# A change to a kernel

A Trainium2 kernel in raw Bass. Each change is traced through the code before it is run; then its result is given, and at the end why.

## The inputs

From the reference program:

~~~python
D_MODEL = 1024
BATCH = 1
SEQ = 512
DEPTH = 1
GRID_W = 64
CTX_LEN = 256
DA_HEADS = 4
DA_HEAD_DIM = 64
DA_V_DIM = 2 * DA_HEAD_DIM
DA_WIDTH = DA_HEADS * DA_V_DIM
HG_HEADS = 4
HG_HEAD_DIM = 128
HG_WIDTH = HG_HEADS * HG_HEAD_DIM
MIX_WIDTH = DA_WIDTH + HG_WIDTH
IN_WIDTH = 3 * DA_WIDTH + 5 * HG_WIDTH
SPLITS = (DA_WIDTH, 2 * DA_WIDTH, 3 * DA_WIDTH, 3 * DA_WIDTH + HG_WIDTH,
          3 * DA_WIDTH + 2 * HG_WIDTH, 3 * DA_WIDTH + 3 * HG_WIDTH, 3 * DA_WIDTH + 4 * HG_WIDTH)
CTX_KV_END = 3 * DA_WIDTH + 3 * HG_WIDTH
CTX_SPLITS = (DA_WIDTH, 2 * DA_WIDTH, 2 * DA_WIDTH + HG_WIDTH, 2 * DA_WIDTH + 2 * HG_WIDTH)
CHUNK = 64
Q_BLOCK = 128
N_EXPERTS = 16
CAPACITY_FACTOR = 2
EXPERT_FF = 1024
ROPE_THETA = 10000.0
NORM_EPS = 1e-6
N_MIXERS = 3
N_LAYERS_A = len(range(0, DEPTH, N_MIXERS))
N_LAYERS_B = len(range(1, DEPTH, N_MIXERS))
N_LAYERS_C = len(range(2, DEPTH, N_MIXERS))
RMS_EPS = 1e-6
D_FF = 4 * D_MODEL
CONV_W = 4
GDN_DK = 128
GDN_DV = 128
def setup_inputs(seed=0):
    out = dict(first_inputs(seed))
    for name, value in second_inputs(seed + 1).items():
        if name != "x":
            out[name + "_2"] = value
    return out
def setup_inputs(seed=0):
    import zlib
    import numpy as np
    out = dict(_drawn_inputs(seed))
    spreads = {}
    factors = {'norm_post_ffn': 3.047,
     'norm_mix_g_2': 3.326,
     'norm_mlp_g_2': 11.962,
     'gdn_o_norm_g_2': 18.12,
     'final_norm_g_2': 7.689}
    for name, (base, spread) in spreads.items():
        noise = np.random.default_rng([zlib.crc32(name.encode()), seed]).standard_normal(out[name].shape)
        drawn = base * np.exp(spread * noise) if base else spread * noise
        out[name] = jnp.asarray(drawn.astype(out[name].dtype))
    for name, factor in factors.items():
        out[name] = (out[name] * factor).astype(out[name].dtype)
    return out
~~~

## The kernel

This version passes the check below. Parts that the changes do not touch are left out, as marked.

~~~python
import math
import numpy as np
import concourse.bass as bass
import concourse.mybir as mybir
F32 = mybir.dt.float32
F32R = mybir.dt.float32r
U8 = mybir.dt.uint8
ALU = mybir.AluOpType
ACT = mybir.ActivationFunctionType
BF16 = mybir.dt.bfloat16
FLOOR = -32768.0
AX = mybir.AxisListType
P = 128
D = 1024
KD = D // P
T = 512
TC = 256
TT = T // P
# ... lines 19 to 21 left out
COLS = 512
# ... lines 23 to 27 left out
EXPERTS = 16
# ... lines 29 to 31 left out
GH = 8
CONV_W = 4
LEVELS = [1, 2, 4, 8, 16, 32, 64]
KB = 1024
# ... lines 36 to 42 left out
def shape_constants():
    i = np.arange(P)
    ident = np.eye(P, dtype=np.float32)
# ... lines 46 to 52 left out
    after = (i[:, None] > i[None, :]).astype(np.float32)
# ... lines 54 to 61 left out
    table = np.concatenate([ident, rot, upto, after, np.cos(ang), np.sin(ang), slot, slot_col], axis=1)
# ... lines 63 to 67 left out
    low = np.stack([m.T for m in masks], axis=1).astype(np.float32)
# ... lines 69 to 75 left out
class Shared:
    pass
TABLE = 4 * P + 2 * T + CAP + 1
def allocate(nc):
    base = (nc.sbuf_base + 31) // 32 * 32
    def place(name, shape, at, dtype=F32):
        return nc.alloc_sbuf_tensor_at(name, shape, dtype, offset=base + at)
    m = Shared()
    m.ring = place("ring", [P, RING, KD, COLS], 0)
    m.table = place("table", [P, TABLE], 64 * KB)
    m.ident = m.table[:, 0:P]
    m.rot = m.table[:, P:2 * P]
    m.upto = m.table[:, 2 * P:3 * P]
    m.after = m.table[:, 3 * P:4 * P]
# ... lines 90 to 102 left out
    m.a1 = place("a1", [P, KD, 2], at)
    m.a2 = place("a2", [P, KD], at + 64)
    m.ones = place("ones", [P, P], at + 96)
    at += 96 + 512
    m.silu_c = place("silu_c", [P, KD, 32], at)
    at += KD * 32 * 4
    gates = at
    m.gate1 = place("gate1", [P, D], at)
    m.gate2 = place("gate2", [P, D], at + 4 * KB)
    at += 8 * KB
    m.eps = place("eps", [P, 1], at)
# ... lines 114 to 129 stand in the diff
    def cut(w, n, r=0):
        return w[r * D:(r + 1) * D, n * COLS:(n + 1) * COLS].rearrange("(k p) n -> p k n", p=P)
    if s < S_REST:
        return cut(I["w_in"][0], IN_ORDER[s - S_IN])
    if s < S_OUT:
        return I["w_ada"][0, P * (s - S_REST):P * (s - S_REST + 1), 2 * D:6 * D]
    if s < S_EXP:
        return cut(I["w_out"][0], s - S_OUT)
# ... lines 138 to 161 left out
def stream(eng, m, I, first, last, freed=None):
    for s in range(first, last):
        if freed is not None and slab_before(s) is not None:
            eng.wait_ge(*freed(slab_before(s)))
        eng.dma_start(slab_tile(m, s), slab_source(I, s)).then_inc(m.slab_loaded[slot_of(s)], 16)
def slab_wait(eng, m, s):
    eng.wait_ge(m.slab_loaded[slot_of(s)], 16 * loads_of(s))
# ... lines 169 to 178 left out
        mm = pe.matmul(out, x, y, start=(start and i == 0), stop=(stop and i == 2))
    return mm
def keep_busy(pe, m, b, n):
    for _ in range(n):
# ... lines 183 to 207 left out
        mm = pe.matmul(m.bank[:, b, 4 * n:4 * n + 4], rows[:, n * P:(n + 1) * P], m.fold[:, :], start=True, stop=True)
# ... lines 209 to 236 left out
    bank = m.bank
# ... lines 238 to 260 left out
        def _(sp):
            sp.dma_start(m.table[:, 0:4 * P], I["k_table"][:, 0:4 * P]).then_inc(table_in, 16)
            for t in range(CT, AT):
                sp.dma_start(x[:, t, :], I["x"][0, (t - CT) * P:(t - CT + 1) * P, :]).then_inc(x_in[t], 16)
            for t in range(CT):
                sp.dma_start(x[:, t, :], I["ctx"][0, t * P:(t + 1) * P, :]).then_inc(x_in[t], 16)
            load_features(sp, m, I, 0, 0, m.ada_in[0][0])
            load_quarter(sp, m, I, 0)
            load_features(sp, m, I, 0, 1, m.ada_in[0][1])
            load_quarter(sp, m, I, 1)
            sp.dma_start(m.table[:, 4 * P:TABLE], I["k_table"][:, 4 * P:TABLE]).then_inc(table_rest_in, 16)
            sp.wait_ge(lat_turned, KD)
            sp.wait_ge(ctx_turned, KD // 2)
            for h in range(2):
                load_features(sp, m, I, 1, h, m.ada_in[1][h])
        @block.gpsimd
        def _(pool):
            pool.memset(m.eps[:, :], EPS).then_inc(consts_set, 1)
            pool.memset(m.ones[:, :], 1.0).then_inc(consts_set, 1)
            pool.memset(sc[:, :, :], 0.0).then_inc(silu_zero, 1)
# ... lines 281 to 414 left out
    p.turned, p.by_cos, p.by_sin, p.rotated = m.sem("rot_turned"), m.sem("rot_by_cos"), m.sem("rot_by_sin"), m.sem("rotated")
# ... lines 416 to 445 left out
        s, i, by_rows, _ = quarters[q]
# ... lines 447 to 456 left out
        s, i, by_rows, _ = quarters[q]
# ... lines 458 to 485 left out
    p.before, p.completes, p.used, p.by_act, p.by_dve, p.emptied = before, completes, used, by_act, by_dve, emptied
# ... lines 487 to 489 left out
def project_in(nc, m, I):
    bank = m.bank
# ... lines 492 to 499 left out
    full = 2 * len(LEVELS) * P
# ... lines 501 to 509 left out
    with nc.Block() as block:
        @block.sync
        def _(sp):
            for i in range(2, 4):
                load_quarter(sp, m, I, i)
            stream(sp, m, I, S_IN + 1, S_IN + 2)
            for n, name in enumerate(("q1", "k1", "q2", "k2")):
                sp.dma_start(lv[:, n, :], I["da_lambda_" + name].partition_broadcast(P)).then_inc(lam_in, 16)
            sp.wait_ge(rows_ready, 1)
            sp.dma_start(wide_masks[:, :], I["k_masks"]).then_inc(masks_in, 16)
            stream(sp, m, I, S_IN + 2, S_IN + 5, lambda s: (w_lo, 4 * (s - S_IN + 1)))
# ... lines 521 to 561 left out
        def _(pool):
            pool.wait_ge(masks_in, 16)
            pool.tensor_copy(m.masks[:, :, :].rearrange("p n q -> p (n q)"), wide_masks[:, 0:full])
            pool.tensor_copy(m.near_masks[:, :, :].rearrange("p n q -> p (n q)"), wide_masks[:, full:]).then_inc(p.masks_cast, 1)
            for u in p.turns[:-1]:
                p.turn_cos(pool, u)
        @block.scalar
        def _(act):
            for k in range(KD):
# ... lines 571 to 575 left out
                act.activation(m.hT[:, k, ctx], m.hT[:, k, ctx], ACT.Identity,
                               scale=m.a1[:, k, 1:2], bias=m.mod[:, k, 1:2]).then_inc(c_mod, 1)
# ... lines 578 to 647 left out
def attention(nc, m, I):
    bank, q, k, v, out = m.bank, m.proj["qT"], m.proj["kT"], m.proj["v"], m.mix_da
# ... lines 650 to 654 left out
    N = len(units)
# ... lines 656 to 659 left out
    st = m.arena("softmax_stats", [P, 5, N, 2], 96)
# ... lines 661 to 669 left out
    turned = m.sem("diff_turned")
# ... lines 671 to 690 left out
        def _(sp):
            stream(sp, m, I, S_IN + 5, S_REST + 2, lambda s: (w_lo, 4 * (s - S_IN + 1)))
        @block.gpsimd
        def _(pool):
            p.turn_cos(pool, p.turns[-1])
# ... lines 696 to 887 left out
def recurrence(nc, m, I):
    bank, q, hv = m.bank, m.proj["hqT"], m.proj["hv"]
    z = (m.proj["zf"], m.proj["zb"])
    kl, qr, S = m.kl, m.qr, m.states
# ... lines 892 to 922 left out
    def cut(h):
# ... lines 924 to 935 left out
    with nc.Block() as block:
        @block.sync
        def _(sp):
            sp.wait_ge(bias_set, 2)
            for g in range(8):
                at = (2 * D + g * COLS)
                q = 32 * (g % 4)
                sp.dma_start(bias[q:q + 1, g // 4, :], I["b_ada"][0:1, at:at + COLS]).then_inc(bias_in, 16)
            for g, name, at in ((0, "norm_post_mix", 0), (1, "norm_post_mix", COLS), (6, "norm_post_ffn", 0), (7, "norm_post_ffn", COLS)):
                q = 32 * (g % 4)
                sp.dma_start(norm[q:q + 1, g // 4, :], I[name][0:1, at:at + COLS]).then_inc(bias_in, 16)
            stream(sp, m, I, S_REST + 2, S_REST + 4, lambda s: (rest_done, s - S_REST + 1))
            sp.dma_start(m.mix_norm_w[:, 0:1], I["da_subln"].rearrange("o p -> p o")).then_inc(weights_in, 16)
            sp.dma_start(m.mix_norm_w[:, 1:2], I["hg_norm"].rearrange("o p -> p o")).then_inc(weights_in, 16)
            stream(sp, m, I, S_REST + 4, S_EXP, lambda s: (rest_done, s - S_REST + 1))
            sp.wait_ge(bias_in, 12 * 16)
            sp.wait_ge(weights_in, 32)
        @block.gpsimd
        def _(pool):
            pool.memset(bias[:, :, :], 0.0).then_inc(bias_set, 1)
            pool.memset(norm[:, :, :], 1.0).then_inc(bias_set, 1)
        @block.vector
        def _(dve):
# ... lines 959 to 1004 left out
            for n, (d, j) in enumerate(gains):
# ... lines 1006 to 1013 left out
                for h in range(H):
                    at = h * AT + orders[d][j]
                    ins = dve.scalar_tensor_tensor(out=S[d][:, j, cut(h)], in0=S[d][:, j - 1, cut(h)], scalar=total(d, nL)[:, at:at + 1],
# ... lines 1017 to 1107 left out
def norm_steps(m, tag, x, xn, st, gate=None, gated=None, weight=None, quarters=False):
    bank = m.bank
    n = Shared()
    n.ready, n.squared, n.rooted, n.inverse, n.gated, n.added = [
        m.sem(f"{tag}_{s}") for s in ("ready", "squared", "rooted", "inverse", "gated", "added")]
    n.summed = m.sem(f"{tag}_summed")
    n.squared2, n.rooted2, n.inverse2, n.scaled, n.scaled_act, n.turned = [
        m.sem(f"{tag}_{s}") for s in ("squared2", "rooted2", "inverse2", "scaled", "scaled_act", "turned")]
    def total(t):
        return bank[:, 2 * t:2 * t + 2, :].rearrange("p a n -> p (a n)")
    def part(t, i):
# ... lines 1119 to 1125 left out
    def act_first(act, t):
# ... lines 1127 to 1130 left out
        act.activation(st[:, 3, t:t + 1], st[:, 2, t:t + 1], ACT.Sqrt, bias=m.eps[:, :], scale=1.0 / D).then_inc(n.rooted, 1)
    def act_root(act, t):
        act.wait_ge(n.added, t + 1)
        act.activation(xn[:, t, :], x[:, t, :], ACT.Square, accum_out=st[:, 5, t:t + 1]).then_inc(n.squared2, 1)
        act.wait_ge(n.squared2, t + 1)
        act.activation(st[:, 6, t:t + 1], st[:, 5, t:t + 1], ACT.Sqrt, bias=m.eps[:, :], scale=1.0 / D).then_inc(n.rooted2, 1)
    def act_scale(act, t):
        src, dst = part(t, 1)
        act.wait_ge(n.inverse2, t + 1)
        act.activation(dst, src, ACT.Copy, scale=st[:, 7, t:t + 1]).then_inc(n.scaled_act, 1)
# ... lines 1141 to 1144 left out
    def dve_gate(dve, t):
        for i in range(2):
            dve.wait_ge(n.squared, 2 * t + i + 1)
            if i:
                dve.tensor_tensor(st[:, 2, t:t + 1], st[:, 0, t:t + 1], st[:, 1, t:t + 1], ALU.add).then_inc(n.summed, 1)
            dve.tensor_tensor(gated(t)[:, cols(i)], bank[:, 2 * t + i, :], gate[:, cols(i)], ALU.mult).then_inc(n.gated, 1)
    def dve_add(dve, t):
# ... lines 1152 to 1156 left out
        dve.reciprocal(st[:, 4, t:t + 1], st[:, 3, t:t + 1]).then_inc(n.inverse, 1)
        dve.wait_ge(n.inverse, t + 1)
        dve.wait_ge(n.gated, 2 * t + 2)
        dve.scalar_tensor_tensor(out=x[:, t, :], in0=gated(t), scalar=st[:, 4, t:t + 1], in1=x[:, t, :],
                                 op0=ALU.mult, op1=ALU.add).then_inc(n.added, 1)
    def dve_second(dve, t):
        dve.wait_ge(n.rooted2, t + 1)
        dve.reciprocal(st[:, 7, t:t + 1], st[:, 6, t:t + 1]).then_inc(n.inverse2, 1)
        dve.wait_ge(n.inverse2, t + 1)
        if weight is None:
            src, dst = part(t, 0)
            dve.tensor_scalar(dst, src, st[:, 7, t:t + 1], None, ALU.mult).then_inc(n.scaled, 1)
        else:
            dve.scalar_tensor_tensor(out=xn[:, t, :], in0=x[:, t, :], scalar=st[:, 7, t:t + 1], in1=weight[:, :],
                                     op0=ALU.mult, op1=ALU.mult).then_inc(n.scaled, 1)
    def turn(pe, t):
        if weight is None:
            pe.wait_ge(n.added, t + 1)
        else:
            pe.wait_ge(n.scaled, t + 1)
        for k in range(KD):
            if weight is None:
                src = x[:, t, :].rearrange("p (r q j) -> p r j q", r=2, j=4)[:, k // 4, k % 4, :]
            else:
                src = xn[:, t, k * P:(k + 1) * P]
            mm = pe.transpose(bank[:, 2 * t + k // 4, (k % 4) * P:(k % 4 + 1) * P], src, m.ident)
            if k % 4 == 3:
                mm.then_inc(n.turned, 1)
# ... lines 1185 to 1190 stand in the diff
    n.hi_out, n.lo_out = m.sem(f"{tag}_hi_out"), m.sem(f"{tag}_lo_out")
    def place(p, t, i):
        return p[:, 4 * i:4 * i + 4, t * P:(t + 1) * P]
    def source(t, i):
        return bank[:, 2 * t + i, :].rearrange("p (k n) -> p k n", n=P)
    def act_hi(act, t):
        for i in range(2):
            act.wait_ge(turned, 2 * t + i + 1)
            act.activation(place(parts[0], t, i), source(t, i), ACT.Copy).then_inc(n.hi_out, 1)
    def dve_lo(dve, t):
        for i in range(2):
            dve.wait_ge(n.hi_out, 2 * t + i + 1)
            dve.tensor_tensor(place(parts[1], t, i), source(t, i), place(parts[0], t, i), ALU.subtract).then_inc(n.lo_out, 1)
# ... lines 1204 to 1208 left out
        mm = product3(pe, m.bank[:, u, cols], (w[0][:, k, :], w[1][:, k, :]), (h[0][:, k, cols], h[1][:, k, cols]),
                      k == 0, k == KD - 1)
    return mm
def mix_and_project(nc, m, I):
    bank, hv, hg, da = m.bank, m.proj["hv"], m.proj["hg"], m.mix_da
# ... lines 1214 to 1221 left out
    o_ready, squared, summed, rooted, inverse, gated_out, da_scaled = [
        m.sem(f"mix_{n}") for n in ("o_ready", "squared", "summed", "rooted", "inverse", "gated", "da_scaled")]
# ... lines 1224 to 1236 left out
    fold = m.arena("fold_groups", [P, EXPERTS], 102.5)
    partial = m.arena("logit_parts", [P, 2, P], 103)
    zeroed, fold_ready, parts_ready, parts_out = [m.sem(f"router_{n}") for n in ("zeroed", "fold", "parts", "parts_out")]
# ... lines 1240 to 1245 stand in the diff
    shifted = m.arena("router_shift", [P, KD, EXPERTS], 118)
    shift_sum = m.arena("router_shift_sum", [P, EXPERTS], 118.5)
    bias = m.arena("router_bias", [P, EXPERTS], 118.625)
    lg = m.logits = m.arena("logits", [P, TT, EXPERTS], 81)
    def heads(v):
        return v.rearrange("p (h v) -> p h v", v=P)
    def weight(half, g):
# ... lines 1253 to 1257 left out
    with nc.Block() as block:
        @block.sync
        def _(sp):
            sp.dma_start(m.vecs[:, V_PREFFN:V_PREFFN + KD].rearrange("p (r j) -> p r j", r=2),
                         I["norm_pre_ffn"][0, :].rearrange("(r p j) -> p r j", r=2, j=4)).then_inc(quarter_in, 16)
            sp.dma_start(m.x[:, :, :], I["x"][0].rearrange("(t p) d -> p t d", p=P)).then_inc(x_in, 16)
            sp.wait_ge(zeroed, 1)
            for r in range(2):
                sp.dma_start(m.w_router[:, 4 * r:4 * r + 4, 0:EXPERTS],
                             I["w_router"][0].rearrange("(r p j) e -> r p j e", r=2, j=4)[r]).then_inc(m.router_in, 16)
            sp.wait_ge(gated_out, TT)
            stream(sp, m, I, S_EXP + 5, S_EXP + 6)
            sp.wait_ge(n.ready, 2 * TT - 1)
            stream(sp, m, I, S_EXP + 4, S_EXP + 5)
            stream(sp, m, I, S_EXP + 1, S_EXP + 2)
            sp.wait_ge(n.ready, 2 * TT)
            stream(sp, m, I, S_EXP, S_EXP + 1)
            stream(sp, m, I, S_EXP + 2, S_EXP + 4)
        @block.gpsimd
        def _(pool):
            pool.memset(m.w_router[:, :, :], 0.0).then_inc(zeroed, 1)
        @block.tensor
        def _(pe):
# ... lines 1281 to 1327 left out
            for c in range(TT):
                lat = slice(c * P, (c + 1) * P)
                for h in range(HEADS):
                    cut = slice(h * P, (h + 1) * P)
# ... lines 1332 to 1372 left out
        def _(act):
            def leading(half, g):
                if g == 0:
                    slab_wait(act, m, S_OUT + half)
                act.activation(w_hi[half][:, 4 * g:4 * g + 4, :], weight(half, g), ACT.Copy,
                               scale=m.mix_w[:, 4 * g:4 * g + 1]).then_inc(w_hi_out, 1)
# ... lines 1379 to 1385 left out
            def take(t):
                act.wait_ge(n.turned, 2 * t + 1)
# ... lines 1388 to 1392 left out
            act.activation(sd[:, TT, :], m.da_ss[:, :, :].rearrange("p t h -> p (t h)"), ACT.Sqrt, bias=m.eps[:, :],
                           scale=1.0 / P).then_inc(da_rooted, 1)
# ... lines 1395 to 1399 left out
            def root(c):
                act.wait_ge(summed, c + 1)
                act.activation(sd[:, c, 0:HEADS], ss[:, c, :], ACT.Sqrt, bias=m.eps[:, :], scale=1.0 / P).then_inc(rooted, 1)
# ... lines 1403 to 1416 left out
            gate_rows(0, m.gate1[:, :])
            for t in range(TT):
                if t + 1 < TT:
                    mix_leading(t + 1)
                if t == 0:
# ... lines 1422 to 1437 stand in the diff
                dve.wait_ge(w_hi_out, 2 * half + g + 1)
                dve.scalar_tensor_tensor(out=weight_lo(half)[:, 4 * g:4 * g + 4, :], in0=weight(half, g), scalar=m.mix_w[:, 4 * g:4 * g + 1],
                                         in1=w_hi[half][:, 4 * g:4 * g + 4, :], op0=ALU.mult, op1=ALU.subtract).then_inc(w_lo_out, 1)
            def mix_rest(t):
                for i in range(2):
                    dve.wait_ge(mix_hi, 2 * t + i + 1)
                    dve.tensor_tensor(a_lo[:, t % 2, 4 * i:4 * i + 4, :], turned_half(t, i), m.mixT[:, 4 * i:4 * i + 4, t * P:(t + 1) * P],
                                      ALU.subtract).then_inc(mix_lo, 1)
            def take(t):
                dve.wait_ge(n.turned, 2 * t + 2)
                dve.tensor_copy(m.h2T[:, 4:8, t * P:(t + 1) * P],
                                bank[:, 2 * t + 1, :].rearrange("p (k n) -> p k n", n=P)).then_inc(h_dve, 1)
            def scale_router():
# ... lines 1451 to 1456 left out
                dve.tensor_tensor(w_in, w_in, m.a2[:, :].unsqueeze(2).to_broadcast([P, KD, EXPERTS]), ALU.mult).then_inc(router_scaled, 1)
            def take_logits(t):
                dve.wait_ge(folded_out, t + 1)
                if t == 0:
                    dve.tensor_copy(bias[:, :], bank[:, 0, TT * EXPERTS:(TT + 1) * EXPERTS]).then_inc(bias_ready, 1)
                    dve.wait_ge(bias_ready, 1)
                dve.wait_ge(n.inverse2, t + 1)
# ... lines 1464 to 1468 left out
            dve.reciprocal(rstd[:, TT, :], sd[:, TT, :]).then_inc(da_inverse, 1)
# ... lines 1470 to 1475 left out
            def finish(c):
                dve.wait_ge(rooted, c + 1)
                dve.reciprocal(rstd[:, c, 0:HEADS], sd[:, c, 0:HEADS]).then_inc(inverse, 1)
                dve.wait_ge(inverse, c + 1)
                for h in range(HEADS):
                    cut = slice(h * P, (h + 1) * P)
                    ins = dve.scalar_tensor_tensor(out=hg[:, c, cut], in0=bank[:, c, cut], scalar=rstd[:, c, h:h + 1], in1=hg[:, c, cut],
                                                   op0=ALU.mult, op1=ALU.mult)
                ins.then_inc(gated_out, 1)
# ... lines 1485 to 1489 left out
            dve.tensor_copy(sel, m.ident.rearrange("p (g n) -> p g n", g=4)[:, :, 0:1].to_broadcast([P, 4, P])).then_inc(sel_ready, 1)
# ... lines 1491 to 1500 left out
            dve.tensor_reduce(fold[:, :], m.ident.rearrange("p (g n) -> p n g", g=4)[:, 0:EXPERTS, :], AX.X, ALU.add).then_inc(fold_ready, 1)
            dve.wait_ge(quarter_in, 16)
            dve.wait_ge(x_in, 16)
            for t in range(TT):
# ... lines 1505 to 1515 left out
                    dve.wait_ge(a2_ready, 1)
                    scale_router()
                if t:
# ... lines 1519 to 1524 stand in the diff
                n.dve_add(dve, t)
# ... lines 1526 to 1532 stand in the diff
    E = EXPERTS
    lg = m.logits
    ex = m.arena("logit_exp", [P, TT, E], 81.5)
    aff = m.aff
    st = m.arena("router_stats", [P, 3, TT], 82.5)
    left = m.arena("aff_left", [E, T], 90)
    chosen = m.arena("chosen", [E, T], 92)
    place = m.arena("place", [E, T], 83)
    ones = m.arena("ones_row", [E, T], 85)
# ... lines 1542 to 1547 stand in the diff
    place_turned = m.sem("place_turned")
    logit_less = m.sem("logit_less_max")
    m.mix_norm_in = m.sem("mix_norm_in")
    with nc.Block() as block:
        @block.sync
        def _(sp):
# ... lines 1554 to 1560 stand in the diff
            for t in range(TT):
                mm = pe.transpose(bank[0:E, 1, t * P:(t + 1) * P], aff[:, t, :], m.ident)
            mm.then_inc(aff_turned, 1)
            keep_busy(pe, m, 5, 14)
            pe.wait_ge(place_ready, 1)
            for t in range(TT):
                mm = pe.transpose(bank[:, 2, t * E:(t + 1) * E], place[:, t * P:(t + 1) * P], m.ident[0:E, 0:E])
            mm.then_inc(place_turned, 1)
        @block.scalar
# ... lines 1570 to 1575 stand in the diff
            dve.memset(ones[:, :], 1.0)
            link(dve.tensor_reduce(st[:, 0, :], lg[:, :, :], AX.X, ALU.max))
            dve.tensor_tensor(lg[:, :, :], lg[:, :, :], st[:, 0, :].unsqueeze(2).to_broadcast([P, TT, E]), ALU.subtract).then_inc(logit_less, 1)
            dve.wait_ge(expd, 1)
            link(dve.tensor_reduce(st[:, 1, :], ex[:, :, :], AX.X, ALU.add))
            link(dve.reciprocal(st[:, 2, :], st[:, 1, :]))
            dve.tensor_tensor(aff[:, :, :], ex[:, :, :], st[:, 2, :].unsqueeze(2).to_broadcast([P, TT, E]), ALU.mult).then_inc(aff_ready, 1)
            dve.wait_ge(aff_turned, 1)
            link(dve.tensor_copy(left[:, :], bank[0:E, 1, :]))
            for _ in range(CAP // 8):
                link(dve.max(top[:, :], left[:, :]))
                link(dve.match_replace(left[:, :], top[:, :], left[:, :], -1.0))
            link(dve.tensor_scalar(chosen[:, :], left[:, :], 0.0, None, ALU.is_lt))
            link(dve.tensor_tensor_scan(place[:, :], ones[:, :], chosen[:, :], 0.0, ALU.mult, ALU.add))
            dve.tensor_tensor(place[:, :], place[:, :], chosen[:, :], ALU.mult).then_inc(place_ready, 1)
            dve.wait_ge(place_turned, 1)
            dve.tensor_copy(m.posT[:, :, :], bank[:, 2, 0:TT * E].rearrange("p (t e) -> p t e", e=E))
def output_norms(m, done):
    bank, x, xn = m.bank, m.x, m.xn3
# ... lines 1595 to 1601 stand in the diff
                   (m.arena("gdn_w_hi_c", [P, KD * P], 80, F32R), m.arena("gdn_w_lo_c", [P, KD * P], 84, F32R)),
                   (m.arena("gdn_w_hi_d", [P, KD * P], 90, F32R), m.small("gdn_w_lo_d", [P, KD * P], 0, F32R))]
    n = norm_steps(m, "out2", x, xn, st, m.gate2, lambda t: m.moe[:, t, :], weight)
    h = split_steps(m, "h3", n.turned, m.h3_parts)
    weight_in = m.mix_norm_in
    m.x_back = m.sem("x2_back")
    w_hi, w_lo = m.sem("gdn_ahead_hi"), m.sem("gdn_ahead_lo")
    m.spilled = m.sem("x3_spilled")
    early = slice(0, T // 2)
# ... lines 1611 to 1616 left out
    def rest(dve, q):
        hi, lo = [shaped(b, False) for b in m.gdn_ahead[q]]
        dve.wait_ge(w_hi, q + 1)
        dve.tensor_tensor(lo, slab_part(m, S_GIN, q, False), hi, ALU.subtract).then_inc(w_lo, 1)
# ... lines 1621 to 1630 left out
    def tensor(pe):
        for t in range(TT):
            if t >= TT // 2:
                pe.wait_ge(done[1], 2 * EXPERTS)
                sums(pe, t)
            for half in range(2):
                cols = slice(half * COLS, (half + 1) * COLS)
                for part in range(2):
                    pe.wait_ge(done[part], 2 * EXPERTS)
# ... lines 1640 to 1671 left out
    def vector(dve):
# ... lines 1673 to 1678 left out
        n.dve_second(dve, 0)
        n.dve_add(dve, 1)
        n.dve_gate(dve, 2)
        n.dve_second(dve, 1)
        n.dve_add(dve, 2)
        h.dve_lo(dve, 0)
        h.dve_lo(dve, 1)
        n.dve_gate(dve, 3)
        n.dve_second(dve, 2)
        n.dve_add(dve, 3)
# ... lines 1689 to 1694 stand in the diff
    n.sync, n.tensor, n.scalar, n.vector = sync, tensor, scalar, vector
    return n
def experts(nc, m, I):
    bank = m.bank
    H = CAP
    PAIRS = EXPERTS // 2
# ... lines 1701 to 1731 left out
    with nc.Block() as block:
        @block.sync
        def _(sp):
            stream(sp, m, I, S_EXP + SLOTS + 1, S_GIN + 2, used)
            sp.wait_ge(*used(X_AFTER))
            sp.dma_start(m.x[:, :, :], m.x_spill[:, :, :]).then_inc(m.x_back, 16)
            stream(sp, m, I, S_GIN + 2, S_GIN + RING, used)
            tail.sync(sp)
        @block.tensor
        def _(pe):
            def gather(i):
                pe.wait_ge(onehot_ready, i + 1)
# ... lines 1744 to 1758 stand in the diff
                    s = at[name, e, r]
                    slab_wait(pe, m, s)
                    for k in range(4):
# ... lines 1762 to 1766 left out
            def turn_hidden(e):
                pe.wait_ge(hid_ready, e + 1)
                for c in range(4):
                    mm = pe.transpose(bank[:, 6, c * P:(c + 1) * P], hid[:, c * P:(c + 1) * P], m.ident)
# ... lines 1771 to 1823 left out
        def _(act):
            def take_in(i):
                act.wait_ge(gathered, i + 1)
                for k in range(4):
                    ins = act.activation(xin[:, k, :], bank[:, 0, k * P:(k + 1) * P], ACT.Identity,
                                         scale=m.a2[:, k:k + 1], bias=m.mod[:, 16 + k, 0:1])
# ... lines 1830 to 1862 left out
        def _(dve):
# ... lines 1864 to 1870 left out
            def take_in(i):
                dve.wait_ge(gathered, i + 1)
                for k in range(4, KD):
                    ins = dve.tensor_scalar(xin[:, k, :], bank[:, 1, (k - 4) * P:(k - 3) * P], m.a2[:, k:k + 1],
# ... lines 1875 to 1916 left out
    bank = m.bank
# ... lines 1918 to 1943 left out
        def _(sp):
            sp.dma_start(rb[:, 0, :], I["gdn_a_log_2"].partition_broadcast(P)).then_inc(rb_in, 16)
            sp.dma_start(rb[:, 1, :], I["gdn_dt_bias_2"].partition_broadcast(P)).then_inc(rb_in, 16)
            sp.wait_ge(zeroed, 1)
            sp.dma_start(wab[:, :, 0:2 * GH], I["gdn_w_in_2"][0, :, 8 * COLS:8 * COLS + 2 * GH].rearrange("(k p) n -> p k n", p=P)).then_inc(w_in, 16)
            stream(sp, m, I, S_GIN + RING, S_GIN + RING + 1)
            stream(sp, m, I, S_GIN + RING + 1, S_GIN + 8, lambda s: (w_lo, 4 * (s - S_GIN + 1) - AHEAD))
            stream(sp, m, I, S_GOUT, S_GOUT + 2, lambda s: (w_lo, 4 * (s - S_GIN + 1) - AHEAD))
# ... lines 1952 to 2080 left out
        def _(pool):
            pool.memset(wab[:, :, :], 0.0).then_inc(zeroed, 1)
            for u in range(QKV):
                pool.wait_ge(sig_ready, u + 1)
                pool.tensor_tensor(m.qkvT[:, u, :], acc[:, u % 2, :], sig[:, u % 2, :], ALU.mult).then_inc(stored, 1)
def gdn_pairs(nc, m, I):
    bank = m.bank
# ... lines 2088 to 2093 left out
    inverse = m.arena("gdn_inv_length", [P, TT, GH], 120.375)
# ... lines 2095 to 2106 left out
    def place(p):
        return sum(len(s) for s in units[:p])
# ... lines 2109 to 2114 left out
    turned = m.sem("gdn_turned")
# ... lines 2116 to 2137 left out
    with nc.Block() as block:
        @block.gpsimd
        def _(pool):
            def after_of(p):
                hh, c, b, hs = pair(p)
                if p >= 2:
                    pool.wait_ge(d_ready, p - 1)
                pool.tensor_tensor(heads(gm[:, p % 2, :]), m.after.unsqueeze(1).to_broadcast([P, 4, P]),
                                   m.g[:, c, hs].unsqueeze(2).to_broadcast([P, 4, P]), ALU.mult).then_inc(gm_ready, 1)
            after_of(0)
            after_of(1)
            for p in range(NP - 2):
                after_of(p + 2)
# ... lines 2151 to 2243 left out
        def _(dve):
# ... lines 2245 to 2275 left out
            for p in range(NP):
# ... lines 2277 to 2289 left out
                for h in range(4):
                    cut = slice(h * P, (h + 1) * P)
                    ins = dve.scalar_tensor_tensor(out=m.negA[:, b, h, :], in0=bank[:, 4, cut], scalar=m.neg_beta[:, c, 4 * hh + h:4 * hh + h + 1],
# ... lines 2293 to 2304 left out
def gdn_inverse(nc, m, I):
    bank = m.bank
# ... lines 2307 to 2310 left out
    w_in, sig, gated = m.sem("gdn_norm_w_in"), m.sem("gdn_gate_sig_ready"), m.sem("gdn_gated")
    X = m.arena("inv_X", [P, 2, 2, G, B], 112)
    masks = m.arena("inv_masks", [P, len(LEVELS), B], 120.5, U8)
    ident, upper = m.inv_ident, m.inv_upper
# ... lines 2315 to 2319 left out
    N = len(rounds)
# ... lines 2321 to 2336 left out
        def _(sp):
            sp.dma_start(w[:, :], I["gdn_o_norm_g_2"].partition_broadcast(P)).then_inc(w_in, 16)
        @block.gpsimd
        def _(pool):
            for d in range(2):
                pool.tensor_copy(masks[half(d), :, :], m.masks[half(d), 0:len(LEVELS), half(d)]).then_inc(masks_set, 1)
            pool.wait_ge(masks_set, 2)
            pool.memset(invT[:, :, :, 0:B], 0.0).then_inc(zero_set, 1)
            pool.wait_ge(zero_set, 1)
            pool.wait_ge(w_in, 16)
            for t in range(TT):
                pool.wait_ge(sig, t + 1)
                pool.tensor_tensor(m.gate[:, t, :], m.gate[:, t, :], sg[:, :], ALU.mult).then_inc(gated, 1)
                pool.wait_ge(gated, t + 1)
                heads = m.gate[:, t, :].rearrange("p (h n) -> p h n", n=P)
                pool.tensor_tensor(heads, heads, w[:, :].unsqueeze(1).to_broadcast([P, GH, P]), ALU.mult)
# ... lines 2353 to 2444 left out
        def _(dve):
            dve.wait_ge(masks_set, 2)
            for r, (l, c) in enumerate(rounds):
                dve.wait_ge(delta, r + 1)
                if l < last:
                    if r >= TT:
                        dve.wait_ge(lower_ready, r - TT + 1)
                    dve.copy_predicated(upper[:, c].rearrange("p g s n -> p s g n"),
                                        masks[:, l].unsqueeze(1).unsqueeze(1).to_broadcast([P, 2, G, B]),
                                        bank[:, delta_base(r):delta_base(r) + 2, 0:G * B].rearrange("p s (g n) -> p s g n", g=G)).then_inc(merged, 1)
                else:
                    dve.tensor_copy(invT[half(0), c, :, half(1)].rearrange("p (g s) n -> p s g n", s=2),
                                    bank[half(0), 4:6, 0:G * B].rearrange("p s (g n) -> p s g n", g=G)).then_inc(merged, 1)
# ... lines 2458 to 2464 left out
def gdn_scan(nc, m, I):
    bank = m.bank
    NB = TT * 2
    S = m.arena("gdn_state", [P, 2, COLS], 112)
# ... lines 2469 to 2477 left out
    with nc.Block() as block:
# ... lines 2479 to 2540 left out
        def _(dve):
            for c in range(TT):
# ... lines 2543 to 2559 left out
                for g in range(2):
# ... lines 2561 to 2564 left out
                    elif c < TT - 1:
                        dve.wait_ge(qs_ready, n - 1)
                        dve.wait_ge(s_ready, n - 1)
                        for h in range(4):
                            ins = dve.scalar_tensor_tensor(out=S[:, g, cut(h)], in0=S[:, g, cut(h)],
# ... lines 2570 to 2586 left out
def gate_steps(m):
# ... lines 2588 to 2593 left out
    n.squared, n.added, n.summed, n.rooted, n.inverse, n.scaled, n.done = [
        m.sem(f"gdn_gate_{s}") for s in ("squared", "added", "summed", "rooted", "inverse", "scaled", "done")]
# ... lines 2596 to 2612 left out
    def act_scale(act, t):
        act.wait_ge(n.inverse, t + 1)
        for h in range(GH):
            cut = slice(h * P, (h + 1) * P)
            ins = act.activation(o[:, t, cut], o[:, t, cut], ACT.Copy, scale=rstd[:, t, h:h + 1])
        ins.then_inc(n.scaled, 1)
# ... lines 2619 to 2621 left out
    n.act_square, n.dve_sum, n.act_root, n.dve_inverse, n.act_scale, n.dve_gate = (
        act_square, dve_sum, act_root, dve_inverse, act_scale, dve_gate)
    return n
def gdn_project_out(nc, m, I):
    bank = m.bank
    x_in = m.sem("x3_again")
    weight = m.arena("mlp_norm_rows", [P, D], 112)
    st = m.arena("out3_stats", [P, 8, TT], 121.5)
# ... lines 2630 to 2653 left out
        def _(sp):
            sp.dma_start(m.x[:, :, :], m.x_spill).then_inc(x_in, 16)
            sp.dma_start(weight[:, :], I["norm_mlp_g_2"][0:1, :].partition_broadcast(P)).then_inc(weight_in, 16)
            for b, (gated, turned) in enumerate(((2, 2), (2, 2), (TT, 2), (TT, TT))):
                sp.wait_ge(gate.done, gated)
                sp.wait_ge(o_turned, 2 * turned)
                sp.dma_start(raw[b][:, :, :], slab_source(I, S_MLP)[:, :, b * P:(b + 1) * P]).then_inc(raw_in[b], 16)
            sp.wait_ge(n.ready, 2 * TT)
            stream(sp, m, I, S_MLP + 1, S_MLP + RING)
            sp.wait_ge(weight_in, 16)
# ... lines 2664 to 2832 left out
def mlp(nc, m, I, out):
    bank, x = m.bank, m.x
# ... lines 2835 to 2846 left out
    st = m.small("final_stats", [P, 5, TT], 4 * KB)
# ... lines 2848 to 2860 left out
    w_in, sums, roots, inverse = m.sem("final_w_in"), m.sem("final_sums"), m.sem("final_roots"), m.sem("final_inverse")
# ... lines 2862 to 2890 left out
    with nc.Block() as block_of_engines:
        @block_of_engines.sync
        def _(sp):
            sp.dma_start(w[:, :], I["final_norm_g_2"].rearrange("(o d) -> o d", o=1).partition_broadcast(P)).then_inc(w_in, 16)
            stream(sp, m, I, S_MLP + RING, S_MLP + RING + 1)
            stream(sp, m, I, S_MLP + RING + 1, S_END, freed)
            for n, t in enumerate(LATE_ORDER):
                sp.wait_ge(by_dve, n + 1)
                sp.wait_ge(by_act, n + 1)
                sp.dma_start(y[:, t, :], x[:, t, :]).then_inc(stored, 16)
            sp.wait_ge(stored, 16 * TT)
# ... lines 2902 to 3005 left out
        def _(dve):
# ... lines 3007 to 3016 left out
            def weight_sum(g, n):
                kind, j = divmod(n, 2)
                b11, b12, b21, b22 = [block(g, h, j) for h in ((0, 0), (1, 0), (0, 1), (1, 1))]
                if kind == 0:
                    slab_wait(dve, m, slab(g, 3))
                    ins = dve.tensor_tensor(b12, b22, b12, ALU.subtract)
                elif kind == 1:
                    dve.wait_ge(weight_sums, 8 * g + 1 + j)
                    dve.wait_ge(w_lo, split_done(g, j))
                    ins = dve.tensor_tensor(b11, b12, b11, ALU.add)
                elif kind == 2:
                    dve.wait_ge(weight_sums, 8 * g + 3 + j)
                    dve.wait_ge(w_lo, split_done(g, 2 + j))
                    ins = dve.tensor_tensor(b21, b21, b11, ALU.subtract)
                else:
                    dve.wait_ge(weight_sums, 8 * g + 5 + j)
                    dve.wait_ge(w_lo, split_done(g, 4 + j))
                    ins = dve.tensor_tensor(b11, b22, b11, ALU.subtract)
                ins.then_inc(weight_sums, 1)
            def row_sum(g, n):
                kind, j = divmod(n, 2)
                a11, a12, a21, a22, z = [row_block(h, j) for h in ((0, 0), (1, 0), (0, 1), (1, 1), None)]
                if kind == 0:
                    dve.wait_ge(squared, KD * g + 2 * j + 2)
                    ins = dve.tensor_tensor(a21, a11, a21, ALU.subtract)
                elif kind == 1:
                    dve.wait_ge(squared, KD * g + 2 * j + 6)
                    dve.wait_ge(row_sums, 8 * g + 1 + j)
                    ins = dve.tensor_tensor(z, a22, a21, ALU.subtract)
                elif kind == 2:
                    dve.wait_ge(row_sums, 8 * g + 3 + j)
                    dve.wait_ge(row_lo, DOWNS * g + j + 1)
                    ins = dve.tensor_tensor(a11, z, a11, ALU.add)
                else:
                    dve.wait_ge(row_sums, 8 * g + 5 + j)
                    dve.wait_ge(row_lo, DOWNS * g + j + 3)
                    ins = dve.tensor_tensor(a12, a12, z, ALU.subtract)
# ... lines 3054 to 3109 left out
        mm = pe.matmul(m.bank[q:q + 32, b + g // 4, :], m.silu_c[:, k, :], w[:, g * COLS:(g + 1) * COLS],
                       start=(k == first), stop=(k == last), skip_group_check=True)
# ... lines 3112 to 3117 left out
def build(nc, I, out, stop=None, dump=None):
# ... lines 3119 to 3133 left out
    m.mix_w = m.arena("mix_w", [P, 2 * HEADS], 121.75)
    m.states = (m.arena("states0", [P, 5, COLS], 92), m.arena("states1", [P, 5, COLS], 102))
    m.kl = (m.arena("hk0", [P, HEADS, TA], 0), m.arena("hk1", [P, HEADS, TA], 12))
    m.qr = (m.scratch("hqr0", [P, HEADS, T], 32), m.scratch("hqr1", [P, HEADS, T], 40))
# ... lines 3138 to 3147 stand in the diff
    m.slot_aff = m.arena("slot_affinity", [P, EXPERTS], 104.5)
    m.xn3 = m.arena("xn3", [P, TT, D], 48)
    NB = 2 * TT
    m.x_spill = nc.dram_tensor("x3_spill", (P, TT, D), F32).ap()
    m.qkvT = m.arena("qkvT", [P, 3 * GH, T], 48)
    m.gate = m.arena("gdn_gate", [P, TT, D], 96)
    m.vtok = m.arena("gdn_vtok", [P, TT, D], 0)
    m.ktok = m.arena("gdn_ktok", [P, TT, D], 16)
# ... lines 3156 to 3168 left out
    def sem(name):
        held.append(nc.alloc_semaphore(name))
        return held[-1]
    m.sem = sem
# ... lines 3173 to 3198 left out
    I = {name: nc.dram_tensor(name, a.shape, mybir.dt.from_np(a.dtype), kind="ExternalInput").ap()
         for name, a in arrays.items()}
# ... lines 3201 to 3204 left out
~~~

## The check

Each version is built for the chip and then run in the instruction-level simulator with its race detector on. The run must end, and the outputs must be finite and agree with the reference within bounds. A version can fail by a data race, a semaphore race, a deadlock, NaN or inf, wrong values, a read of memory that it has not written, or a refusal by the build. The simulator fills memory that was never written with NaN and refuses most reads of bytes that still belong to an earlier tile. The race detector takes semaphore waits and drains, with what follows from them, as order. Queue order serves between TensorE's matmuls and transposes, except in the row-tile case below; on another engine it does not order a compute instruction's write after an earlier compute instruction's read, whatever the distance. It also counts as data races, when nothing orders them, two engines on one PSUM bank and 32-partition quadrant, reads included; two matmuls from different row tiles of one tiling mode into one bank and quadrant; and two Pool instructions in which different Q7 cores both read or both write the same 16 partitions, the cores being counted from each operand's start partition. A wait on an engine's compute instruction covers its earlier compute instructions. Most reads of SBUF or PSUM bytes last written under another tensor's name are refused, padding included.

## Change 1, to the kernel above

~~~diff
--- before.py
+++ after.py
@@ -114,16 +114,17 @@
     m.neg_lam = place("neg_lam", [P, 1], at + 32)
     at += 64
     work = (at + 31) // 32 * 32
-    assert base + work + 122 * KB <= nc.sbuf_usable_end, (base + work, nc.sbuf_usable_end)
+    assert base + work + 124 * KB + 640 <= nc.sbuf_usable_end, (base + work, nc.sbuf_usable_end)
     def arena(name, shape, kb, dtype=F32):
-        size = int(np.prod(shape[1:])) * (1 if dtype == U8 else 4)
-        assert kb * KB + size <= 122 * KB + 0, name
+        size = int(np.prod(shape[1:])) * (1 if dtype == U8 else 2 if dtype == BF16 else 4)
+        assert kb * KB + size <= 124 * KB + 640, name
         return place(name, shape, work + int(kb * KB), dtype)
     def scratch(name, shape, kb, dtype=F32):
         return place(name, shape, kb * KB, dtype)
     def small(name, shape, at, dtype=F32):
         return place(name, shape, gates + at, dtype)
     m.arena, m.scratch, m.small = arena, scratch, small
+    m.wave = [place(f"xn2_top{2 - n}", [P, D], 64 * KB + 4 * P * 4 + n * 2 * KB, BF16) for n in range(2)]
     m.bank = nc.alloc_psum_tensor("bank", [P, 8, COLS], F32)
     return m
 def slab_source(I, s):
@@ -1185,6 +1186,60 @@
     n.act_root, n.act_scale = act_root, act_scale
     n.act_first, n.act_second, n.dve_gate, n.dve_add, n.dve_second, n.turn = act_first, act_second, dve_gate, dve_add, dve_second, turn
     return n
+def third_steps(m, n, st, less):
+    p = Shared()
+    p.top, p.less, p.mid, p.low_done = [m.sem(f"xn2_{s}") for s in ("top", "less", "mid", "low")]
+    def natural(v):
+        return v.rearrange("p (r q j) -> p r q j", r=2, j=4)
+    def turned(v):
+        return v.rearrange("p (j q) -> p q j", j=4)
+    def inverse(dve, t):
+        dve.wait_ge(n.rooted2, t + 1)
+        dve.reciprocal(st[:, 7, t:t + 1], st[:, 6, t:t + 1]).then_inc(n.inverse2, 1)
+    def act_top(act, t):
+        act.wait_ge(n.inverse2, t + 1)
+        for r in range(2):
+            ins = act.activation(turned(m.xn2_top[t][r]), natural(m.x[:, t, :])[:, r], ACT.Copy, scale=st[:, 7, t:t + 1])
+        ins.then_inc(p.top, 1)
+    def dve_less(dve, t):
+        dve.wait_ge(n.inverse2, t + 1)
+        dve.wait_ge(p.top, t + 1)
+        for r in range(2):
+            ins = dve.scalar_tensor_tensor(out=turned(less(t)[:, r * COLS:(r + 1) * COLS]), in0=natural(m.x[:, t, :])[:, r],
+                                           scalar=st[:, 7, t:t + 1], in1=turned(m.xn2_top[t][r]),
+                                           op0=ALU.mult, op1=ALU.subtract)
+        ins.then_inc(p.less, 1)
+    def act_full(act, t):
+        act.wait_ge(n.inverse2, t + 1)
+        act.activation(turned(less(t)[:, COLS:]), natural(m.x[:, t, :])[:, 1], ACT.Copy, scale=st[:, 7, t:t + 1]).then_inc(p.full, 1)
+    def dve_full(dve, t):
+        dve.wait_ge(n.inverse2, t + 1)
+        dve.tensor_scalar(turned(less(t)[:, 0:COLS]), natural(m.x[:, t, :])[:, 0], st[:, 7, t:t + 1], None, ALU.mult).then_inc(p.full, 1)
+    def act_top_of_full(act, t):
+        act.wait_ge(p.full, 2)
+        for r in range(2):
+            ins = act.activation(m.xn2_top[t][r], less(t)[:, r * COLS:(r + 1) * COLS], ACT.Copy)
+        ins.then_inc(p.top, 1)
+    def pool_less(pool, t):
+        pool.wait_ge(p.top, t + 1)
+        for r in range(2):
+            cut = slice(r * COLS, (r + 1) * COLS)
+            ins = pool.tensor_tensor(less(t)[:, cut], less(t)[:, cut], m.xn2_top[t][r], ALU.subtract)
+        ins.then_inc(p.less, 1)
+    def act_mid(act, t):
+        act.wait_ge(p.less, t + 1)
+        act.activation(m.xn2_mid[t][:, :], less(t), ACT.Copy).then_inc(p.mid, 1)
+    def low(eng, t):
+        eng.wait_ge(p.mid, t + 1)
+        eng.tensor_tensor(m.xn2_low[t][:, :], less(t), m.xn2_mid[t][:, :], ALU.subtract).then_inc(p.low_done, 1)
+    p.full = m.sem("xn2_full")
+    p.dve_full, p.act_top_of_full = dve_full, act_top_of_full
+    p.inverse, p.act_top, p.dve_less, p.act_full, p.pool_less, p.act_mid, p.low = inverse, act_top, dve_less, act_full, pool_less, act_mid, low
+    return p
+def xn2_part(m, part, t, k):
+    if part == 0:
+        return m.xn2_top[t][k // 4][:, (k % 4) * P:(k % 4 + 1) * P]
+    return (m.xn2_mid, m.xn2_low)[part - 1][t][:, k * P:(k + 1) * P]
 def split_steps(m, tag, turned, parts):
     bank = m.bank
     n = Shared()
@@ -1240,6 +1295,7 @@
     gated = m.arena("out1_gated", [P, 2, D], 94)
     st = m.arena("out1_stats", [P, 8, TT], 102)
     n = norm_steps(m, "out1", m.x, m.xn2, st, m.gate1, lambda t: gated[:, t % 2, :], quarters=True)
+    m.parts = third_steps(m, n, st, lambda t: gated[:, t % 2, :])
     h_act, h_dve = m.sem("h2_by_act"), m.sem("h2_by_dve")
     router_scaled, shift_ready, shift_summed, bias_ready = [m.sem(f"router_{s}") for s in ("scaled", "shift", "shift_sum", "bias")]
     folded_out, logits_out = m.sem("router_folded"), m.sem("router_logits_out")
@@ -1422,16 +1478,17 @@
                     gate_rows(1, m.gate2[:, :])
                 if t:
                     take(t - 1)
+                    m.parts.act_mid(act, t - 1)
                 n.act_first(act, t)
                 if t:
                     take_parts(t - 1)
                 n.act_root(act, t)
                 act.dma_start(m.x_spill[:, t, :], m.x[:, t, :]).then_inc(m.x_kept, 16)
                 if t + 1 < TT:
-                    n.act_scale(act, t)
+                    m.parts.act_top(act, t)
             take(TT - 1)
             take_parts(TT - 1)
-            n.act_scale(act, TT - 1)
+            m.parts.act_full(act, TT - 1)
         @block.vector
         def _(dve):
             def rest(half, g):
@@ -1519,6 +1576,8 @@
                     take(t - 1)
                 if t >= 2:
                     take_logits(t - 2)
+                if t:
+                    m.parts.low(dve, t - 1)
                 if t == 0:
                     dve.wait_ge(gates_out, 1)
                 n.dve_gate(dve, t)
@@ -1526,7 +1585,10 @@
                 if t + 1 == TT:
                     take_logits(t - 1)
                     take(t)
-                n.dve_second(dve, t)
+                m.parts.inverse(dve, t)
+                if t + 1 < TT:
+                    m.parts.dve_less(dve, t)
+            m.parts.dve_full(dve, TT - 1)
             take_logits(TT - 1)
 def route(nc, m, I):
     bank = m.bank
@@ -1542,6 +1604,9 @@
     top = m.arena("top8", [E, 8], 87)
     expd = m.sem("logit_exp_ready")
     step = m.sem("router_step")
+    parts = m.parts
+    less = m.arena("affinity_less", [P, TT, E], 104.75)
+    aff_top, aff_less, aff_mid = m.sem("aff_top"), m.sem("aff_less"), m.sem("aff_mid")
     aff_ready = m.sem("aff_ready")
     aff_turned = m.sem("aff_turned")
     place_ready = m.sem("place_ready")
@@ -1554,7 +1619,7 @@
             stream(sp, m, I, S_EXP + 6, S_EXP + 7)
             sp.wait_ge(m.x_kept, 16 * TT)
             stream(sp, m, I, S_EXP + 7, S_EXP + 9)
-            sp.dma_start(m.table[:, 4 * P:4 * P + 2 * T], I["norm_mix_g_2"][0:1, :].partition_broadcast(P)).then_inc(m.mix_norm_in, 16)
+            sp.dma_start(m.gate1[:, :], I["norm_mix_g_2"][0:1, :].partition_broadcast(P)).then_inc(m.mix_norm_in, 16)
         @block.tensor
         def _(pe):
             pe.wait_ge(aff_ready, 1)
@@ -1570,6 +1635,21 @@
         def _(act):
             act.wait_ge(logit_less, 1)
             act.activation(ex[:, :, :], lg[:, :, :], ACT.Exp).then_inc(expd, 1)
+            parts.act_top_of_full(act, TT - 1)
+            act.activation(m.ident_narrow[:, :], m.ident, ACT.Copy)
+            act.wait_ge(aff_ready, 1)
+            act.activation(m.aff_parts[:, 0], aff[:, :, :], ACT.Copy).then_inc(aff_top, 1)
+            parts.act_mid(act, TT - 1)
+            act.wait_ge(aff_less, 1)
+            act.activation(m.aff_parts[:, 1], less[:, :, :], ACT.Copy).then_inc(aff_mid, 1)
+        @block.gpsimd
+        def _(pool):
+            parts.pool_less(pool, TT - 1)
+            pool.wait_ge(aff_top, 1)
+            pool.tensor_tensor(less[:, :, :], aff[:, :, :], m.aff_parts[:, 0], ALU.subtract).then_inc(aff_less, 1)
+            parts.low(pool, TT - 1)
+            pool.wait_ge(aff_mid, 1)
+            pool.tensor_tensor(m.aff_parts[:, 2], less[:, :, :], m.aff_parts[:, 1], ALU.subtract)
         @block.vector
         def _(dve):
             link = chain(dve, step)
@@ -1595,7 +1675,7 @@
     last = EXPERTS // 2 - 1
     st = m.arena("out2_stats", [P, 8, TT], 110)
     unused = m.arena("root_of_eps", [P, 1], 104)
-    weight = m.table[:, 4 * P:4 * P + 2 * T]
+    weight = m.gate1
     m.h3_parts = (m.arena("h3T_hi", [P, KD, T], 16, F32R), m.arena("h3T_lo", [P, KD, T], 0, F32R))
     m.gdn_ahead = [(m.arena("gdn_w_hi_a", [P, KD * P], 94, F32R), m.arena("gdn_w_lo_a", [P, KD * P], 98, F32R)),
                    (m.arena("gdn_w_hi_b", [P, KD * P], 102, F32R), m.arena("gdn_w_lo_b", [P, KD * P], 106, F32R)),
@@ -1689,6 +1769,7 @@
         rest(dve, 2)
         h.dve_lo(dve, 2)
         n.dve_second(dve, 3)
+        dve.wait_ge(n.scaled, TT)
         rest(dve, 3)
         h.dve_lo(dve, 3)
     n.sums, n.first_act, n.first_dve = sums, first_act, first_dve
@@ -1744,15 +1825,17 @@
                 if i >= 2:
                     pe.wait_ge(summed, NS * (i - 1))
                 for k in range(KD):
-                    for t in range(TT):
-                        mm = pe.matmul(bank[:, k // 4, (k % 4) * P:(k % 4 + 1) * P], m.xn2[:, t, k * P:(k + 1) * P],
-                                       m.onehot[:, t, :], start=(t == 0), stop=(t == TT - 1))
+                    for part in range(3):
+                        for t in range(TT):
+                            mm = pe.matmul(bank[:, k // 4, (k % 4) * P:(k % 4 + 1) * P], xn2_part(m, part, t, k), m.onehot[:, t, :],
+                                           start=(part == 0 and t == 0), stop=(part == 2 and t == TT - 1))
                 mm.then_inc(gathered, 1)
                 for t in range(TT):
-                    pe.transpose(bank[:, 2, t * P:(t + 1) * P], m.onehot[:, t, :], m.ident)
-                for t in range(TT):
-                    mm = pe.matmul(bank[:, 3, 0:2], m.onehot[:, t, :], m.aff[:, t, 2 * i:2 * i + 2],
-                                   start=(t == 0), stop=(t == TT - 1))
+                    pe.matmul(bank[:, 2, t * P:(t + 1) * P], m.onehot[:, t, :], m.ident_narrow[:, :], start=True, stop=True)
+                for part in range(3):
+                    for t in range(TT):
+                        mm = pe.matmul(bank[:, 3, 0:2], m.onehot[:, t, :], m.aff_parts[:, part, t, 2 * i:2 * i + 2],
+                                       start=(part == 0 and t == 0), stop=(part == 2 and t == TT - 1))
                 mm.then_inc(onehot_used, 1)
             def up_product(e, name, b, part_ready, ready):
                 for r in range(2):
@@ -3138,10 +3221,19 @@
     m.mixT = m.scratch("mixT", [P, KD, T], 32, F32R)
     m.x = m.arena("x", [P, TT, D], 32)
     m.xn2 = m.arena("xn2", [P, TT, D], 48)
+    top = [[m.arena("xn2_top0", [P, D], 122, BF16)[:, r * COLS:(r + 1) * COLS] for r in range(2)]]
+    for t in (1, 2):
+        top.append([m.wave[2 - t][:, r * COLS:(r + 1) * COLS] for r in range(2)])
+    top.append([m.arena("xn2_top3%d" % r, [P, COLS], kb, BF16)[:, :] for r, kb in enumerate((89, 105))])
+    m.xn2_top = top
+    m.xn2_mid = [m.arena("xn2_mid%d" % t, [P, D], 48 + 4 * t, BF16) for t in range(TT)]
+    m.xn2_low = [m.arena("xn2_low%d" % t, [P, D], 50 + 4 * t, BF16) for t in range(TT)]
+    m.ident_narrow = m.arena("ident_narrow", [P, P], 124, BF16)
+    m.aff_parts = m.arena("affinity_parts", [P, 3, TT, EXPERTS], 124.25, BF16)
     m.h2T = m.arena("h2T", [P, KD, T], 64)
     m.moe = m.arena("expert_sum", [P, TT, D], 64)
     m.y = (m.arena("expert_out_hi", [P, D], 80, F32R), m.arena("expert_out_lo", [P, D], 84, F32R))
-    m.onehot = m.arena("onehot", [P, TT, P], 88)
+    m.onehot = m.arena("onehot", [P, TT, P], 88, BF16)
     m.spread = m.arena("spread", [P, 2, T], 90, F32R)
     m.aff = m.arena("affinity", [P, TT, EXPERTS], 104)
     m.posT = m.arena("placeT", [P, TT, EXPERTS], 104.25)
~~~

### Trace

1. The diff, hunk by hunk.
 - `allocate`: the arena grows from 122 KB to 124 KB + 640 bytes, BF16 counts 2 bytes, and `m.wave` puts two bf16 tiles over table columns from 4P.
 - `third_steps`, `xn2_part`: new helpers with semaphores top, less, mid, low, full.
 - `mix_and_project`: `act_scale`/`dve_second` give way to `act_top`, `dve_less`, `act_mid`, `low`, with `act_full`/`dve_full` for t=3.
 - `route`: t=3 is finished, `aff` is split, a Pool block appears, and the norm weight DMA goes to `gate1`.
 - `output_norms`: `weight = m.gate1`, plus a wait on `n.scaled`.
 - `gather`: three bf16 parts and a matmul against `ident_narrow` in bank 2.
 - `build`: new arenas, and `onehot` becomes BF16.

2. Space. `xn2_top0` is 1024·2 = 2048 bytes at 122 KB, ending at 124 KB. `ident_narrow` takes 256 bytes, ending at 124.25 KB. `aff_parts` is 3·4·16·2 = 384 bytes, ending at 124 KB + 640, exactly the new bound. The total cannot be formed: the lines between the table and `a1` are left out. Known bytes: ring 65536 (table starts at 64 KB), table about 6.4 KB, gates 8192, `silu_c` 1024, arena 127616, roughly 208.8 thousand of about 212,800. Part of the rest is unprinted, so this stays open.

3. Overlaps inside the arena. `onehot` is now 88 to 89, `xn2_top30` 89 to 90, `spread` starts at 90. `affinity_less` is 256 bytes at 104.75, ending at 105, and `xn2_top31` is 105 to 106. `aff`, `posT` and `slot_aff` end below 104.75. `gated` holds 94 to 102, and route's printed tiles are at 81 to 87, 90 to 94 and 104. No printed live tile collides. `gdn_w_hi_b` covers 102 to 106, but already covered `posT` and `aff`, so its write had to follow the gathers; `xn2_top31` is read in `gather` before `onehot_used` rises.

4. The wave tiles. The table starts at 64 KB; 4P columns are 2048 bytes, and two 2 KB tiles cover columns 4P to 4P+2T, the cosine and sine. The last printed `turn_cos` is in `attention`, an earlier block. Slot columns begin at 4P+2T and stay untouched. Names: t=1 takes `wave[1]`, "xn2_top1"; t=2 takes `wave[0]`, "xn2_top2".

5. Layout. `natural` gives [p, q, j] from column r·512+4q+j; `turned` puts it at j·128+q. The transposes in `turn` use the same k = 4r+j order. `xn2_part` takes half k//4 and chunk k%4, so weights and scales `a2[:, k]` still agree.

6. First trip, t=0. DVE `inverse` waits `rooted2 >= 1` and raises `inverse2` to 1. ACT `act_top` waits for it and raises `top` to 1; `dve_less` waits both and overwrites `gated[:, 0]`. Does that race with `dve_add(0)` reading the same bytes? `rooted2` follows ACT's wait on `added >= 1`, so the read has completed.

7. Middle trip, t=2. ACT `act_mid(1)` waits `less >= 2`, met by `dve_less(1)` in DVE trip 1. DVE `low(1)` waits `mid >= 2`, then `dve_gate(2)` writes `gated[:, 0]`. Readers of the old contents were `act_mid(0)` and `low(0)`. `act_mid(0)` is covered by `low(0)`'s own wait. Is `low(0)`, a DVE read, finished? `mid = 2` follows `less = 2`, raised by a DVE instruction after `low(0)`, and a wait covers earlier instructions. Closed.

8. `xn2_mid[t]` and `xn2_low[t]` overlie `xn2[:, t]`, where `act_root` writes its Square. `act_root` itself waits `squared2 >= t + 1`, before `mid`, and `low` follows `mid`. They are ordered.

9. Last trip, t=3. `act_full` and `dve_full` write opposite halves of `gated[:, 1]` after `inverse2 >= 4`; `full` reaches 2. In route `act_top_of_full` waits 2 and raises `top` from 3 to 4. `pool_less` waits 4, raises `less` to 4; `act_mid(3)` waits 4, raises `mid` to 4; Pool `low` waits 4. Only the full count satisfies each wait, so no other increment can meet one.

10. Cyclic waiting. ACT needs `logit_less`, then `full`, then `aff_ready`; DVE needs only `expd` before `aff_ready`, and ACT issues that first. Pool's `aff_top` precedes ACT's wait on `less`, which comes from `pool_less`, Pool's first instruction. Pool then waits `mid`, raised after `act_mid`; `aff_less` is raised before that wait. No cycle. In mix, the dropped `scaled` and `scaled_act` increments have no printed waiter for out1 (`turn` with no weight waits `added`); PE lines are left out.

11. Affinity split. Pool writes `less`, ACT waits `aff_less` and raises `aff_mid`, and Pool waits `aff_mid` before reading its own `less`, so that same-engine read is ordered too. All operands start at partition 0 and lie in SBUF, so each Q7 core keeps its own 16 partitions and the PSUM ban does not apply. The last Pool write and the `ident_narrow` copy carry no increment; their consumers are in the next block, as with the `posT` copy.

12. `gate1`. The DMA writes it after the block that read it as a gate, and `weight_in` is the same semaphore. `gdn_w_lo_d` is at small offset 0, the same bytes. `rest(dve, 3)` would overwrite rows read by `dve_second(3)`; the added `dve.wait_ge(n.scaled, TT)` needs 4, and `dve_second` raises one per t. Closed. Lines in experts are left out, so whether it has other small tiles is not seen.

13. Gather. Both operands are bf16 in every new matmul and outputs are fp32 in PSUM. Each group has one start at part 0, t=0 and one stop at part 2, t=3. The Trainium skill states that `first_mm` clears a bank's written bits but not its data, so earlier finished chunks in banks 0 to 2 survive. Three 8-bit parts carry an fp32 significand and the one-hot is exact, so precision holds.

14. Forecast. No fault follows from the printed lines. The riskiest new access is the reuse of `gated` as `less` across trips, closed by `eng.wait_ge(p.mid, t + 1)` with the chain behind it; next is `gdn_w_lo_d` over `gate1`, closed by the `n.scaled` wait. The unprinted space total and hidden tiles remain the doubt. A pass is expected.

Verdict before the run: it passes the check (chance of passing: 77 in 100).

### Result

The version passed the check. It also gave the right result on a Trainium2 chip.

## Why change 1 passed

A near version failed with a data race:

~~~text
RaceCondition: Single-core race (core 0)
WRITE(gdn_w_lo_d_5074) without proper synchronization with prior op READ(gate1_59) which is DVE instruction #650, but this WRITE is only synchronized with DVE instructions through #649.
[cut]
~~~

From that version to this one:

~~~diff
--- before.py
+++ after.py
@@ -1770,4 +1770,5 @@
         h.dve_lo(dve, 2)
         n.dve_second(dve, 3)
+        dve.wait_ge(n.scaled, TT)
         rest(dve, 3)
         h.dve_lo(dve, 3)
~~~

The easiest place to break is the tail of `vector(dve)`. The norm weight is now `weight = m.gate1`, placed at `gates`. `gdn_w_lo_d` is placed with `m.small(..., 0, F32R)`, which is also `gates + 0`, and it is 1024 × 4 = 4096 bytes, exactly the size of `gate1`. So `dve_second(3)` reads through `in1=weight[:, :]` the bytes that `rest(dve, 3)` then writes as `lo`.

DVE queue order does not help: by the check's stated rule, queue order on that engine does not order a write after an earlier read. The wait in `rest` on `w_hi` concerns the split, not this read.

`dve.wait_ge(n.scaled, TT)` does. Each `dve_second` raises `scaled` by 1, so 4 is met only once the fourth read is complete.

The near version differs by that line alone. Its message names READ(gate1_59) by DVE #650 and WRITE(gdn_w_lo_d_5074), synchronized only through #649. Likely #650 is the `scalar_tensor_tensor` of `dve_second(3)`, and #649 its reciprocal, on which DVE already waits. In the kernel before the change the weight lay in `m.table`, so the write met no such read. The near version on a chip: not run.

The trace in hindsight. The forecast was right. Step 12 decided it: it found that `gdn_w_lo_d` lies on the bytes of `gate1` and that the added wait needs 4, with one increment per `dve_second`; the near version's message names those same two tensors. Step 2 left the space total open because lines of the layout are left out; the passing build settles that it fits. Steps 3, 4 and 10 leaned on left-out lines for other tiles, the table's last readers and waiters on the dropped increments; the simulator pass settles these for the check. The correct result on a chip shows this version working there, and says nothing of the near one.

To carry over. When a buffer is moved onto bytes that another name already reuses, find the last read under the first name and the first write under the second; if both are on VectorE, look for a wait that covers the read, or a drain, since this check does not take queue order for a write after a read.
